# A change to a kernel

A Trainium2 kernel in Tile. Each change is traced through the code before it is run; then its result is given, and at the end why.

## The inputs

From the reference program:

~~~python
D_MODEL = 1024
BATCH = 1
SEQ = 1024
DEPTH = 2
HEAD_DIM = 64
NSA_HEADS = 8
NSA_GROUPS = 2
NSA_HPG = NSA_HEADS // NSA_GROUPS
CMP_BLOCK = 32
CMP_STRIDE = 16
CMP_HIDDEN = 256
SEL_BLOCK = 64
N_SEL = 8
WINDOW = 512
FORCE_BONUS = 1e4
DSA_HEADS = 8
IDX_HEADS = 4
IDX_DIM = 64
DSA_TOPK_MAX = 256
Q_BLOCK = 128
N_BUCKETS = 32
T5_MAX_DIST = 128
N_ATTN_HEADS = NSA_HEADS + DSA_HEADS
LRU_WIDTH = 512
LRU_BLOCKS = 8
LRU_BLOCK_DIM = LRU_WIDTH // LRU_BLOCKS
CONV_WIDTH = 4
LRU_C = 8.0
MLSTM_HEADS = 4
MLSTM_DIM = 128
MLSTM_WIDTH = MLSTM_HEADS * MLSTM_DIM
MLSTM_CHUNK = 64
PLE_DIM = 256
RMS_EPS = 1e-6
NEG = -1e30
N_EVEN = (DEPTH + 1) // 2
N_ODD = DEPTH // 2
NSA_WIDTH = NSA_HEADS * HEAD_DIM
DSA_WIDTH = DSA_HEADS * HEAD_DIM
NSA_KV = NSA_GROUPS * HEAD_DIM
ATTN_SPLITS = (NSA_WIDTH, 6 * NSA_KV, 3 * NSA_HEADS, NSA_WIDTH,
               DSA_WIDTH, HEAD_DIM, HEAD_DIM, IDX_HEADS * IDX_DIM, IDX_DIM, IDX_HEADS, DSA_WIDTH)
ATTN_IN = sum(ATTN_SPLITS)
~~~

The reference program's inputs, by name, type and shape:

~~~text
x: float32 [1, 1024, 1024]
p: float32 [2, 1, 1024, 256]
norm_g: float32 [2, 1024]
final_g: float32 [1024]
ple_w: float32 [2, 256, 1024]
ple_gate_w: float32 [2, 1024, 1024]
t5_table: float32 [32, 16]
attn_w_in: float32 [1, 1024, 3292]
attn_w_out: float32 [1, 1024, 1024]
cmp_pos_k: float32 [1, 32, 64]
cmp_w1_k: float32 [1, 2048, 256]
cmp_w2_k: float32 [1, 256, 64]
cmp_pos_v: float32 [1, 32, 64]
cmp_w1_v: float32 [1, 2048, 256]
cmp_w2_v: float32 [1, 256, 64]
rec_w_in: float32 [1, 1024, 3592]
rec_w_out: float32 [1, 1024, 1024]
lru_conv_w: float32 [1, 4, 512]
lru_conv_b: float32 [1, 512]
lru_wa: float32 [1, 8, 64, 64]
lru_ba: float32 [1, 512]
lru_wx: float32 [1, 8, 64, 64]
lru_bx: float32 [1, 512]
lru_lambda: float32 [1, 512]
mlstm_conv_w: float32 [1, 4, 1024]
mlstm_conv_b: float32 [1, 1024]
mlstm_b_i: float32 [1, 4]
mlstm_b_f: float32 [1, 4]
~~~

## The kernel

This version passes the check below. Parts that the changes do not touch are left out, as marked.

~~~python
import math
from contextlib import ExitStack
import numpy as np
import concourse.bass as bass
import concourse.tile as tile
from concourse import mybir
from concourse._compat import with_exitstack
F32 = mybir.dt.float32
F32R = mybir.dt.float32r
BF = mybir.dt.bfloat16
I32 = mybir.dt.int32
AF = mybir.ActivationFunctionType
OP = mybir.AluOpType
AX = mybir.AxisListType
S = 1024
D = 1024
KT = 8
NT = 8
BIG = 1e30
# ... lines 20 to 26 stand in the diff
def trunk_kernel(ctx: ExitStack, tc: tile.TileContext, a, out, taps=None):
# ... lines 28 to 34 stand in the diff
    def tmp(dt=F32, name="tmp", shape=(128, 1024)):
        return tmpp.tile(list(shape), dt, name=name, tag="tmp")
    def mm2(name="mm2"):
# ... lines 38 to 66 stand in the diff
    def square_sum(x, acc):
        if acc is None:
            acc = tmp(name="acc")
            A.activation(acc, x, AF.Square)
            return acc
        sq = tmp(name="sq")
        A.activation(sq, x, AF.Square)
        V.tensor_tensor(acc, acc, sq, OP.add)
        return acc
    def rstd(acc):
# ... lines 77 to 83 stand in the diff
        V.tensor_tensor(v[:, 2], v[:, 1], v[:, 1], OP.mult)
        V.tensor_tensor(v[:, 2], v[:, 2], v[:, 0], OP.mult)
        V.tensor_scalar(v[:, 2], v[:, 2], -0.5, 1.5, op0=OP.mult, op1=OP.add)
        V.tensor_tensor(v[:, 1], v[:, 1], v[:, 2], OP.mult)
        r = mm2("ps_rs")
        for t in range(NT):
            T.matmul(r[:, t * 128:(t + 1) * 128], v[:, 1, t:t + 1].to_broadcast([128, 128]), ident,
                     start=True, stop=True)
        return r
    def normed(x, g, r):
        hh, hl = [], []
        for k in range(KT):
            t = tmp(name="hn")
            V.scalar_tensor_tensor(t, x[k], gn[:, g, k:k + 1], r, op0=OP.mult, op1=OP.mult)
            h, l = big(F32R, "hh"), big(F32R, "hl")
            split(h, l, t)
            hh.append(h)
            hl.append(l)
        return hh, hl
    def weights(src, shape, hold=False):
        w = wts.tile([128, 1024], F32, name="w", tag="w")
        n = int(np.prod(shape))
        v = w[:, :n].rearrange("p (a b) -> p a b", a=shape[0])
        nc.sync.dma_start(v, src)
        wh, wl = (big(F32R, "wh"), big(F32R, "wl")) if hold else (
            wts.tile([128, 1024], F32R, name="wh", tag="wh"), wts.tile([128, 1024], F32R, name="wl", tag="wl"))
        split(wh[:, :n], wl[:, :n], w[:, :n], G)
        return (wh[:, :n].rearrange("p (a b) -> p a b", a=shape[0]),
                wl[:, :n].rearrange("p (a b) -> p a b", a=shape[0]))
    def mm3(ps, wh, wl, xh, xl, first, last):
        T.matmul(ps, wh, xh, start=first, stop=False)
        T.matmul(ps, wh, xl, start=False, stop=False)
        T.matmul(ps, wl, xh, start=False, stop=last)
    def proj(src, xh, xl, nk=KT, ps=None):
        wh, wl = weights(src, (nk, 128))
        if ps is None:
            t = mm2("ps_proj")
            ps = [t[:, :512], t[:, 512:]]
        else:
            t = None
        for c in range(2):
            sl = slice(c * 512, (c + 1) * 512)
# ... lines 126 to 139 stand in the diff
        for e in range(2):
            own, oth = slice(e * 64, e * 64 + 64), slice(64 - e * 64, 128 - e * 64)
            A.activation(dst[e][own], ps[own], AF.Copy, scale=scale)
            V.scalar_tensor_tensor(dst[e][oth], ps[own], scale, rd(dst[e][own]), op0=OP.mult, op1=OP.subtract)
    def stack_k(ps, own, kh, kl):
        oth = slice(64 - own.start, 128 - own.start)
        A.activation(kh[own], ps[own], AF.Copy)
        A.activation(kh[oth], ps[own], AF.Copy)
        V.tensor_tensor(kl[own], ps[own], rd(kh[own]), OP.subtract)
        V.tensor_tensor(kl[oth], ps[own], rd(kh[own]), OP.subtract)
    def stack_hl(ps, own, k):
# ... lines 151 to 157 stand in the diff
        stack_q(proj(a["wa"][c], hh, hl), q2, 1.0)
        qi += q2
    ps = proj(a["wa"][2], hh, hl)
    ki, kb = pair(), big(F32R, "kb")
    stack_k(ps, lo, *ki)
    stack_hl(ps, hi, kb)
    vals = l0.tile([128, NT, 5, 64], F32, name="vals")
    gate = l0.tile([128, NT, 24], F32, name="gate")
    wi = l0.tile([128, NT, 4], F32, name="wi")
    wbh, wbl = [], []
    for k in range(0, KT, 2):
        h, l = weights(a["wb"][:, k:k + 2, :], (2, 348), True)
        wbh += [h[:, 0], h[:, 1]]
        wbl += [l[:, 0], l[:, 1]]
    for t in range(NT):
        ps = mm1("ps_tok")
        sl = slice(t * 128, (t + 1) * 128)
        for k in range(KT):
            mm3(ps[:, :348], hh[k][:, sl], hl[k][:, sl], wbh[k], wbl[k], k == 0, k == KT - 1)
# ... lines 177 to 191 stand in the diff
                m = min(512, n - c)
                T.matmul(ps[:, c:c + m], qi[h][:, t * 128:(t + 1) * 128], ki[0][:, c:c + m], start=True, stop=False)
                T.matmul(ps[:, c:c + m], qi[h][:, t * 128:(t + 1) * 128], ki[1][:, c:c + m], start=False, stop=True)
            r = tmp(name="relu")
            A.activation(r[:, :n], ps[:, :n], AF.Relu)
            if h == 0:
# ... lines 198 to 216 stand in the diff
    for c in range(3):
# ... lines 218 to 230 stand in the diff
    ps = mm1("ps_bc")
    for i in range(15):
# ... lines 233 to 238 stand in the diff
    nc.scalar.dma_start(w2, a["w2"])
# ... lines 240 to 253 stand in the diff
            V.memset(b[:, :, :, 63:], 0.0)
            for g in range(2):
                k2 = src[g][:]
                win = bass.AP(tensor=k2.tensor, offset=k2.offset + q * 16, ap=[k2.ap[0], [2, 8], [16, 63]])
                V.tensor_tensor(b[:, :, g, :63], win,
                                pos[:, w, q * 8:q * 8 + 8].unsqueeze(2).to_broadcast([128, 8, 63]), OP.add)
            h, l = pair(n=("bh", "bl"))
            b = b.rearrange("p l g c -> p (l g c)")
            split(h, l, b)
            bh.append(h)
            bl.append(l)
        ps = mm1("ps_hid")
        for q in range(4):
            wh, wl = weights(a["w1"][w][:, q * 4:q * 4 + 4, :], (4, 256))
            for i in range(4):
                j = q * 4 + i
                sl = slice((j % 8) * 128, (j % 8) * 128 + 128)
                mm3(ps[:, :256], bh[j // 8][:, sl], bl[j // 8][:, sl], wh[:, i], wl[:, i], j == 0, j == 15)
        hid = tmp(name="hid", shape=(128, 256))
        A.activation(hid, ps[:, :256], AF.Sigmoid)
        V.tensor_tensor(hid, ps[:, :256], hid, OP.mult)
        pt = mm1("ps_hidt")
        for c in range(2):
            T.transpose(pt[:, c * 128:(c + 1) * 128], hid[:, c * 128:(c + 1) * 128], ident)
        hidt = tmp(name="hidt", shape=(128, 2, 128))
        A.activation(hidt.rearrange("p a b -> p (a b)"), pt[:, :256], AF.Copy)
        ps = mm1("ps_cmp")
        if w == 0:
            for c in range(2):
                T.matmul(ps[:64, :128], w2[:, 0, c, :], hidt[:, c, :], start=c == 0, stop=c == 1)
            stack_hl(ps[:, :128], lo, kcs)
        else:
            for c in range(2):
                T.matmul(ps[:, :64], hidt[:, c, :], w2[:, 1, c, :], start=c == 0, stop=c == 1)
# ... lines 288 to 341 stand in the diff
        elif vi >= 2:
            V.tensor_tensor(st[:, 3:4], st[:, 3:4], scale, OP.mult)
            A.activation(L[:, :n], L[:, :n], AF.Copy, scale=st[:, 3:4])
        else:
            V.tensor_scalar(L[:, :n], L[:, :n], st[:, 3:4], scale, op0=OP.mult, op1=OP.mult)
        return L
    def transposed(L, t, k0):
        nk = t + 1 - k0 // 128
        ps = []
        for b in range(0, nk, 4):
            m = min(4, nk - b)
            pt = psum.tile([128, 512], F32, name="ps_pt", tag="pt", bufs=2)
            for i in range(m):
                T.transpose(pt[:, i * 128:(i + 1) * 128], L[:, (b + i) * 128:(b + i + 1) * 128], ident)
            p = small.tile([128, 512], F32, name="pt", bufs=4)
            A.activation(p[:, :m * 128], pt[:, :m * 128], AF.Copy)
            ps += [p[:, i * 128:(i + 1) * 128] for i in range(m)]
        return ps
    def weighted(ps, O, h, k0, vi, last):
        rows = slice((h % 2) * 64, (h % 2) * 64 + 64)
        cols = slice((h // 2) * 128, (h // 2) * 128 + 128)
        for i, p in enumerate(ps):
# ... lines 364 to 370 stand in the diff
                         start=i == 0, stop=i == 1)
        pc = small.tile([128, 4, 64], F32, name="pc")
        st = small.tile([128, 4, 4], F32, name="stc")
        bc = lambda x: x.unsqueeze(2).to_broadcast([128, 4, 64])
        V.tensor_tensor(pc, s[:, :256].rearrange("p (h c) -> p h c", h=4),
                        biasc[:, g * 4:g * 4 + 4, 56 - 8 * t:120 - 8 * t], OP.add)
        V.tensor_reduce(st[:, 0], pc, AX.X, OP.min)
        V.tensor_tensor(pc, pc, bc(st[:, 0]), OP.subtract)
        A.activation(pc, pc, AF.Exp, scale=-1.0)
        V.scalar_tensor_tensor(pc, pc, TINY, pc, op0=OP.is_ge, op1=OP.mult)
# ... lines 381 to 387 stand in the diff
        if t >= 4:
            w = small.tile([128, 160], F32, name="imp")
            V.tensor_reduce(w[:, :64], pc.rearrange("p h c -> p c h"), AX.X, OP.add)
# ... lines 391 to 403 stand in the diff
        A.activation(p, pt[:, :256], AF.Copy)
# ... lines 405 to 455 stand in the diff
        if u.cmp is None:
            T.matmul(u.O[:, :256], zb[:, :128], zb, start=True, stop=False, skip_group_check=True)
        else:
# ... lines 459 to 476 stand in the diff
            if j < len(units):
# ... lines 478 to 487 stand in the diff
            if 0 <= b < len(units):
                i, k = units[b]
                d = ready[i].heads[k]
                pend[b] = transposed(pend[b], d["t"], d["k0"])
            c = j - ahead
            if 0 <= c:
                i, k = units[c]
# ... lines 495 to 510 stand in the diff
        V.memset(thr[:, t - 2:t - 1], 511.5 - 128 * (t + 1) if t in act_t else 255.5)
    cnt = const.tile([128, 6], F32, name="cnt")
    pre = const.tile([128, 6], I32, name="pre")
    cand = const.tile([128, 6], I32, name="cand")
    ncand = const.tile([128, 6], F32, name="ncand")
    keep = const.tile([128, 6], I32, name="keep")
    junk = l0.tile([128, 1024], BF, name="junk")
    junka = l0.tile([128, 1024], BF, name="junka")
    def count(t, thresh, op, dst):
        n = 128 * (t + 1)
        V.tensor_scalar(junk[:, :n], xs[t], thresh, None, op0=op, op1=OP.add, accum_out=dst)
    for t in range(2, NT):
# ... lines 523 to 538 left out
    V.tensor_scalar(kth, kth, TINY, None, op0=OP.is_ge)
    V.tensor_tensor(kth, kth, pre.bitcast(F32), OP.mult)
    for t in range(2, NT):
        j = slice(t - 2, t - 1)
        n = 128 * (t + 1)
        w = tmp(name="tk")
        V.tensor_scalar(w[:, :n], xs[t], kth[:, j], INF, op0=OP.is_lt, op1=OP.mult)
        V.tensor_tensor_reduce(w[:, :n], w[:, :n], xs[t], 1.0, INF, OP.add, OP.min, kth[:, j])
        count(t, kth[:, j], OP.is_gt, cnt[:, j])
        V.tensor_scalar(cnt[:, j], cnt[:, j], -1.0, 256.0, op0=OP.mult, op1=OP.add)
        V.tensor_scalar(junk[:, :n], xs[t], kth[:, j], None, op0=OP.is_equal)
        rank = tmp(name="rank")
        V.tensor_tensor_scan(rank[:, :n], junk[:, :n], zero.to_broadcast([128, n]), 0.0, op0=OP.add, op1=OP.max)
# ... lines 552 to 574 stand in the diff
        for k in range(2):
            w = tmp(name="p")
            nc.sync.dma_start(w, a["p"][l, k])
            h, q = ple.tile([128, S], F32R, name="ph", tag="p", bufs=4), ple.tile([128, S], F32R, name="pl", tag="p", bufs=4)
            split(h, q, w)
            ph.append(h)
            pl.append(q)
        xo = []
        acc = None
        for c in range(KT):
            pp = [mm1("ps_ple"), mm1("ps_ple")]
            proj(a["plew"][l, c], ph, pl, nk=2, ps=pp)
            ps = proj(a["gatew"][l, c], [h for h, _ in x1], [q for _, q in x1])
            x = big(name="xo")
            A.activation(x, ps, AF.Sigmoid)
            for i in range(2):
                V.tensor_tensor(x[:, i * 512:(i + 1) * 512], pp[i], x[:, i * 512:(i + 1) * 512], OP.mult)
            V.tensor_tensor(x, x, rd(x1[c][0]), OP.add)
            V.tensor_tensor(x, x, rd(x1[c][1]), OP.add)
            acc = square_sum(x, acc)
            xo.append(x)
        return xo, acc
    def load_x(c):
# ... lines 598 to 621 stand in the diff
    lif = l1.tile([128, NT, 8], F32, name="lif")
    for grp in range(2):
        n = 264 if grp == 0 else 256
        w8 = [], []
        for k in range(0, KT, 4 if grp else 2):
            m = 4 if grp else 2
            h, l = weights(a["rb"][:, k:k + m, 256:520] if grp == 0 else a["rb"][:, k:k + m, :256], (m, n), grp == 0)
            for i in range(m):
                w8[0].append(h[:, i])
                w8[1].append(l[:, i])
        for t in range(NT):
            ps = mm1("ps_v")
            sl = slice(t * 128, (t + 1) * 128)
            for k in range(KT):
                mm3(ps[:, :n], hh[k][:, sl], hl[k][:, sl], w8[0][k], w8[1][k], k == 0, k == KT - 1)
# ... lines 637 to 679 left out
    ps = mm1("ps_bm")
    T.matmul(ps[:, :N32], cst[:, C_TRI:C_TRI + 128], flat(lf), start=True, stop=True)
    V.tensor_copy(bm[:, 0], ps[:, :N32])
    ps = mm1("ps_m")
# ... lines 684 to 686 left out
    ps = mm1("ps_last")
# ... lines 688 to 696 left out
    V.tensor_tensor(gt[:, U], b_, m_, OP.subtract)
    V.tensor_tensor(gt[:, PREV], gt[:, U], mp, OP.add)
    V.tensor_tensor(gt[:, AS], flat(li), b_, OP.subtract)
    V.tensor_tensor(gt[:, WK], bl_, ml_, OP.subtract)
# ... lines 701 to 703 left out
    A.activation(gt[:, PREV], gt[:, PREV], AF.Exp)
    A.activation(gt[:, WK:], gt[:, WK:], AF.Exp)
    def conv(ps, c):
        x = tmp(name="conv")
        A.activation(x, ps, AF.Identity, bias=cw[:, c, 4:5], scale=cw[:, c, 3:4])
        for i in range(1, 4):
            V.scalar_tensor_tensor(x[:, i:], ps[:, :S - i], cw[:, c, 3 - i:4 - i], x[:, i:], op0=OP.mult, op1=OP.add)
        return x
# ... lines 712 to 724 stand in the diff
    hs = []
    for c in range(4):
        x = conv(proj(a["ra"][c], hh, hl), c)
        xh, xl = tmp(F32R, "xh"), tmp(F32R, "xl")
        split(xh, xl, x)
        gs = []
        for i in range(2):
            ps = mm2("ps_g")
            for j in range(2):
                sl = slice(j * 512, (j + 1) * 512)
                mm3(ps[:, sl], gws[0][:, i * 4 + c], gws[1][:, i * 4 + c], xh[:, sl], xl[:, sl], True, True)
            g = tmp(name="g")
            A.activation(g, ps, AF.Sigmoid, bias=vec[:, i, c:c + 1])
            gs.append(g)
        r, ig = gs
        V.tensor_tensor(x, x, ig, OP.mult)
        A.activation(ig, r, AF.Tanh, scale=s8[:, c:c + 1])
        A.activation(r, r, AF.Exp, scale=s8[:, c:c + 1])
        h = big(name="hs")
        A.activation(h, r, AF.Square)
        V.scalar_tensor_tensor(h, h, 1.0, ig, op0=OP.add, op1=OP.mult)
        A.activation(h, h, AF.Sqrt, scale=-1.0)
# ... lines 747 to 754 stand in the diff
        sl = slice(t * 128, (t + 1) * 128)
        col = lambda k, h: gt[:, k, t * 4 + h:t * 4 + h + 1]
        h4 = lambda x: x.rearrange("p (h e) -> p h e", h=4)
        pu = mm1("ps_u")
        for h in range(4):
            T.matmul(pu[:, h * 128:(h + 1) * 128], col(U, h).to_broadcast([128, 128]), ident, start=True, stop=True)
        e = small.tile([128, 512], F32, name="e")
        V.tensor_tensor(h4(e[:]), h4(pu[:]), cst[:, C_MLC:C_MLC + 128].unsqueeze(1).to_broadcast([128, 4, 128]), OP.add)
        for h in range(4):
            A.activation(e[:, h * 128:(h + 1) * 128], e[:, h * 128:(h + 1) * 128], AF.Exp, bias=col(AS, h))
        pS = mm1("ps_S")
        for h in range(4):
            T.matmul(pS[:, h * 128:(h + 1) * 128], qk[4 + h][:, sl], qk[h][:, sl], start=True, stop=True)
        V.tensor_tensor(e, pS, e, OP.mult)
        num = small.tile([128, 4, 129], F32, name="num")
# ... lines 770 to 793 left out
        pt = mm1("ps_ht")
        for h in range(4):
            T.transpose(pt[:, h * 128:(h + 1) * 128], num[:, h, :128], ident)
            A.activation(ht[h][:, sl], pt[:, h * 128:(h + 1) * 128], AF.Copy)
        if t < NT - 1:
            pk = mm1("ps_k")
            for h in range(4):
                T.transpose(pk[:, h * 128:(h + 1) * 128], qk[4 + h][:, sl], ident)
            kw_ = small.tile([128, 512], F32, name="kw", bufs=1)
            V.tensor_tensor(h4(kw_[:]), h4(pk[:]), gt[:, WK, t * 4:t * 4 + 4].unsqueeze(2).to_broadcast([128, 4, 128]), OP.mult)
            for p in range(2):
                pc = mm1("ps_C")
                for h in (2 * p, 2 * p + 1):
                    o = pc[:, (h % 2) * 256:(h % 2) * 256 + 129]
                    T.matmul(o, kw_[:, h * 128:(h + 1) * 128], vx[:, t, h], start=True, stop=True)
                    if t:
# ... lines 810 to 817 stand in the diff
        g = tmp(name="zg")
        A.activation(g, ps, AF.Sigmoid)
        V.tensor_tensor(g, ps, g, OP.mult)
        V.tensor_tensor(hs[c], hs[c], g, OP.mult)
    for c in range(4):
        ps = proj(a["ra"][16 + c], hh, hl)
        g = tmp(name="og")
        A.activation(g, ps, AF.Sigmoid)
        V.tensor_tensor(ht[c], ht[c], g, OP.mult)
        ps = proj(a["ra"][20 + c], hh, hl)
        g = tmp(name="zg")
        A.activation(g, ps, AF.Sigmoid)
        V.tensor_tensor(g, ps, g, OP.mult)
# ... lines 831 to 848 stand in the diff
    r2 = rstd(acc)
    for c in range(KT):
# ... lines 851 to 858 stand in the diff
    c = np.zeros((128, C_END), np.float32)
    r = np.arange(128)[:, None]
    j = np.arange(128)[None, :]
    c[:, C_ID:C_ID + 128] = r == j
    c[:, C_W:C_W + 128] = np.where(j > r, 0.0, BIG)
    c[:, C_CM:C_CM + 128] = np.where(j > r, -BIG, 0.0)
    t = np.arange(S).reshape(8, 128).T[:, :, None]
# ... lines 866 to 868 left out
    c[:, C_FORCE:C_FORCE + 128] = np.where(nb * 64 <= t, 1e4 * forced, -BIG).reshape(128, 128)
    c[:, C_ANY] = np.arange(128) >= 31
    c[:, C_TRI:C_TRI + 128] = r <= j
    c[:, C_LAST:C_LAST + 128] = r == 127
# ... lines 873 to 875 left out
    nf = np.maximum(n, 1).astype(np.float32)
# ... lines 877 to 882 left out
def _layout(i):
    o = {}
    tiles = lambda w: w.reshape(-1, 128, w.shape[-1])
# ... lines 886 to 894 left out
    cols = lambda s, n: w[:, s:s + n]
# ... lines 896 to 912 left out
    bd = np.zeros((2, 4, 2, 64, 2, 64), np.float32)
# ... lines 914 to 933 left out
~~~

## The check

Each version is built for the chip and then run in the instruction-level simulator with its race detector on. The run must end, and the outputs must be finite and agree with the reference within bounds. A version can fail by a data race, a semaphore race, a deadlock, NaN or inf, wrong values, a read of memory that it has not written, or a refusal by the build. The simulator fills memory that was never written with NaN and refuses most reads of bytes that still belong to an earlier tile. Tile gives a tile its slot at its first write; tiles of one tag take their slots in the order in which the code first writes them, while other ready work may be reordered; a deadlock over slots is found when the kernel is built.

## Change 1, to the kernel above

~~~diff
--- before.py
+++ after.py
@@ -20,7 +20,7 @@
 INF = 3e38
 TINY = 1.1754943508222875e-38
 EPS = 1e-6
-C_ID, C_W, C_CM, C_FORCE, C_ANY, C_TRI, C_LAST, C_MLC, C_END = 0, 128, 512, 640, 768, 769, 897, 1025, 1153
+C_ID, C_TRI, C_LAST, C_MLC, C_W, C_CM, C_FORCE, C_ANY, C_END = 0, 128, 256, 384, 512, 896, 1024, 1152, 1153
 def rd(ap):
     return ap.bitcast(F32)
 @with_exitstack
@@ -28,7 +28,7 @@
     nc = tc.nc
     T, V, A, G = nc.tensor, nc.vector, nc.scalar, nc.gpsimd
     const = ctx.enter_context(tc.tile_pool(name="const", bufs=1))
-    bigp = ctx.enter_context(tc.tile_pool(name="bigp", bufs=32))
+    bigp = ctx.enter_context(tc.tile_pool(name="bigp", bufs=28))
     dram = ctx.enter_context(tc.tile_pool(name="dram", bufs=1, space=bass.MemoryType.DRAM))
     def big(dt=F32, name="big", shape=(128, 1024)):
         return bigp.tile(list(shape), dt, name=name, tag="big")
@@ -38,29 +38,27 @@
         return psum.tile([128, 1024], F32, name=name, tag="mm", bufs=2)
     def mm1(name="mm1"):
         return psum.tile([128, 512], F32, name=name, tag="m1", bufs=4)
-    def tap(name, ap):
-        if taps is not None and name in taps:
-            nc.sync.dma_start(taps[name], ap)
     scopes = {}
     def enter(name, **kw):
         scopes[name] = ExitStack()
         return scopes[name].enter_context(tc.tile_pool(name=name, reuse_waits="tile", **kw))
-    def leave(name):
-        scopes.pop(name).close()
-    tmpp = enter("tmp0", bufs=3)
+    def leave(*names):
+        for n in names:
+            scopes.pop(n).close()
+    tmpp = enter("tmp0", bufs=2)
     l0 = enter("l0", bufs=1)
+    wts = enter("wts", bufs=2)
     psum = enter("ps0", bufs=1, space=bass.MemoryType.PSUM)
-    wts = enter("wts", bufs=2)
-    small = enter("small", bufs=2)
-    cst = const.tile([128, C_END], F32, name="cst")
-    nc.scalar.dma_start(cst, a["cst"])
+    small = enter("small", bufs=1)
+    cst = const.tile([128, C_W], F32, name="cst")
+    cst0 = l0.tile([128, C_END - C_W], F32, name="cst0")
     ident = cst[:, C_ID:C_ID + 128]
     gn = const.tile([128, 3, KT], F32, name="gn")
-    nc.scalar.dma_start(gn, a["gn"])
     ones = const.tile([128, 128], F32, name="ones")
     V.memset(ones, 1.0)
     zero = const.tile([128, 1], F32, name="zero")
     V.memset(zero, 0.0)
+    lo, hi = slice(0, 64), slice(64, 128)
     def split(h, l, src, eng=V):
         A.activation(h, src, AF.Copy)
         eng.tensor_tensor(l, src, rd(h), op=OP.subtract)
@@ -77,7 +75,7 @@
         ps = mm1("ps_ss")
         for t in range(NT):
             T.matmul(ps[:, t:t + 1], acc[:, t * 128:(t + 1) * 128], ones[:, :1], start=True, stop=True)
-        v = small.tile([128, 3, NT], F32, name="rs")
+        v = small.tile([128, 3, NT], F32, name="rs", bufs=1)
         V.tensor_scalar(v[:, 0], ps[:, :NT], 1.0 / D, EPS, op0=OP.mult, op1=OP.add)
         A.activation(v[:, 1], v[:, 0], AF.Sqrt)
         V.reciprocal(v[:, 1], v[:, 1])
@@ -126,14 +124,14 @@
             for k in range(nk):
                 mm3(ps[c], wh[:, k, :], wl[:, k, :], xh[k][:, sl], xl[k][:, sl], k == 0, k == nk - 1)
         return t
-    xt = []
-    acc = None
-    for k in range(KT):
-        x = big(name="x")
-        nc.sync.dma_start(x, a["x"][k])
-        acc = square_sum(x, acc)
-        xt.append(x)
-    hh, hl = normed(xt, 0, rstd(acc))
+    def halves(src, xh, xl, evac):
+        wh, wl = weights(src, (KT, 128))
+        for c in range(2):
+            ps = psum.tile([128, 512], F32, name="ps_d", tag="d", bufs=2)
+            sl = slice(c * 512, (c + 1) * 512)
+            for k in range(KT):
+                mm3(ps, wh[:, k, :], wl[:, k, :], xh[k][:, sl], xl[k][:, sl], k == 0, k == KT - 1)
+            evac(c, sl, ps)
     def pair(dt=F32R, n=("kh", "kl")):
         return big(dt, n[0]), big(dt, n[1])
     def stack_q(ps, dst, scale):
@@ -151,7 +149,18 @@
         oth = slice(64 - own.start, 128 - own.start)
         A.activation(k[own], ps[own], AF.Copy)
         V.tensor_tensor(k[oth], ps[own], rd(k[own]), OP.subtract)
-    lo, hi = slice(0, 64), slice(64, 128)
+    xt = []
+    for k in range(KT):
+        x = big(name="x")
+        (nc.sync if k % 2 == 0 else nc.scalar).dma_start(x, a["x"][k])
+        xt.append(x)
+    nc.scalar.dma_start(cst, a["cst"][:, :C_W])
+    nc.scalar.dma_start(cst0, a["cst"][:, C_W:])
+    nc.scalar.dma_start(gn, a["gn"])
+    acc = None
+    for k in range(KT):
+        acc = square_sum(xt[k], acc)
+    hh, hl = normed(xt, 0, rstd(acc))
     qi = []
     for c in range(2):
         q2 = pair(n=("qi", "qi"))
@@ -177,15 +186,11 @@
         A.activation(vals[:, t].rearrange("p a b -> p (a b)"), ps[:, :320], AF.Copy)
         A.activation(gate[:, t], ps[:, 320:344], AF.Sigmoid)
         V.tensor_scalar(wi[:, t], ps[:, 344:348], 0.0625, None, op0=OP.mult)
-    xs_home = {}
+    xall = l0.tile([128, 4224], F32, name="xall")
     xs = {}
     for t in range(2, NT):
         n = 128 * (t + 1)
-        if t == 4:
-            xs[t] = xs_home[2][:, 384:1024]
-        else:
-            xs_home[t] = big(name="xs")
-            xs[t] = xs_home[t][:, :n]
+        xs[t] = xall[:, 64 * t * (t + 1) - 384:64 * t * (t + 1) - 384 + n]
         for h in range(4):
             ps = mm2("ps_idx")
             for c in range(0, n, 512):
@@ -198,19 +203,15 @@
                 V.tensor_scalar(xs[t], r[:, :n], wi[:, t, 0:1], None, op0=OP.mult)
             else:
                 V.scalar_tensor_tensor(xs[t], r[:, :n], wi[:, t, h:h + 1], xs[t], op0=OP.mult, op1=OP.add)
-        V.tensor_tensor(xs[t][:, n - 128:], xs[t][:, n - 128:], cst[:, C_CM:C_CM + 128], OP.add)
-    for t in range(2, NT):
-        tap("xs%d" % t, xs[t])
-    tap("vals", vals.rearrange("p a b c -> p (a b c)"))
-    tap("gate", gate.rearrange("p a b -> p (a b)"))
-    tb = small.tile([97, 3, 16], F32, name="tb", bufs=1)
-    tbb = small.tile([97, 16], BF, name="tbb", bufs=1)
-    tbp = small.tile([96, 16], BF, name="tbp", bufs=1)
+        V.tensor_tensor(xs[t][:, n - 128:], xs[t][:, n - 128:], cst0[:, C_CM - C_W:C_CM - C_W + 128], OP.add)
+    tb = small.tile([97, 3, 16], F32, name="tb")
+    tbb = small.tile([97, 16], BF, name="tbb")
+    tbp = small.tile([96, 16], BF, name="tbp")
     for c in range(3):
         nc.scalar.dma_start(tb[c * 32:c * 32 + 32, 0], a["t5"])
         nc.scalar.dma_start(tb[c * 32:c * 32 + 32, 1], bass.AP(
             tensor=a["t5"].tensor, offset=a["t5"].offset + 31 * 16, ap=[[0, 32], [1, 16]]))
-    ohb = small.tile([97, 383], BF, name="ohb", bufs=1)
+    ohb = small.tile([97, 383], BF, name="ohb")
     nc.gpsimd.dma_start(ohb, a["oh"])
     V.memset(tbb[96:97], BIG)
     V.tensor_tensor(tb[:96, 2], tb[:96, 1], tb[:96, 0], OP.subtract)
@@ -218,13 +219,16 @@
         V.tensor_copy(tbp, tb[:96, 2])
         V.tensor_copy(tbb[c * 32:c * 32 + 32], tbp[c * 32:c * 32 + 32])
         V.tensor_tensor(tb[:96, 2], tb[:96, 2], tbp, OP.subtract)
-    biasn = l0.tile([128, 16, 256], F32, name="biasn")
+    bd = dram.tile([4, 128, 4, 256], F32, name="bd")
+    biasn = small.tile([128, 16, 256], F32, name="biasn")
     for b in range(8):
         ps = mm1("ps_b")
         for i in range(32):
             j = b * 32 + i
             T.matmul(ps[:, i * 16:(i + 1) * 16], ohb[:, 255 - j:383 - j], tbb, start=True, stop=True)
         A.activation(biasn[:, :, b * 32:(b + 1) * 32], ps.rearrange("p (j h) -> p h j", h=16), AF.Copy)
+    for g in range(4):
+        nc.sync.dma_start(bd[g], biasn[:, g * 4:g * 4 + 4])
     biasc = l0.tile([128, 8, 120], F32, name="biasc")
     G.memset(biasc[:, :, :48], 0.0)
     G.memset(biasc[:, :, 63:], BIG)
@@ -233,6 +237,40 @@
         c = i - 8
         T.matmul(ps[:, i * 16:(i + 1) * 16], ohb[:, 96 - 16 * c:224 - 16 * c], tbb, start=True, stop=True)
     A.activation(biasc[:, :, 48:63], ps[:, :240].rearrange("p (j h) -> p h j", h=16)[:, :8], AF.Copy)
+    qd = dram.tile([4, NT, 64, 2, 4, 128], F32, name="qd")
+    zd = dram.tile([8, 128, S], F32, name="zd")
+    od = dram.tile([8, 128, S], F32, name="od")
+    kvc = []
+    for w in range(2):
+        ps = proj(a["wa"][3 + w], hh, hl)
+        src = []
+        for g in range(2):
+            own = slice(g * 64, g * 64 + 64)
+            k2 = big(name="kc2")
+            A.activation(k2[lo], ps[own], AF.Copy)
+            V.tensor_copy(k2[hi, :1023], ps[own, 1:])
+            src.append(k2)
+        kvc.append(src)
+    ks, kw = [], []
+    for c, dst in ((5, ks), (6, kw)):
+        ps = proj(a["wa"][c], hh, hl)
+        for own in (lo, hi):
+            k = big(F32R, "ksw")
+            stack_hl(ps, own, k)
+            dst.append(k)
+    def store_q(c, q2, t0, n):
+        for i in range(2):
+            for e in range(2):
+                nc.sync.dma_start(qd[c // 2, t0:t0 + n, :, i, (c % 2) * 2 + e, :].rearrange("t d q -> d t q"),
+                                  rd(q2[i][e * 64:e * 64 + 64, :n * 128]).rearrange("d (t q) -> d t q", t=n))
+    def evac_q(ps, q2):
+        A.activation(q2[0], ps, AF.Copy, scale=-0.125)
+        V.scalar_tensor_tensor(q2[1], ps, -0.125, rd(q2[0]), op0=OP.mult, op1=OP.subtract)
+    for c in range(4):
+        ps = proj(a["wa"][7 + c], hh, hl)
+        q2 = [tmp(F32R, "qst") for _ in range(2)]
+        evac_q(ps, q2)
+        store_q(c, q2, 0, NT)
     pos = small.tile([128, 2, 16], F32, name="pos", bufs=1)
     nc.scalar.dma_start(pos, a["pos"])
     w2 = l0.tile([128, 2, 2, 64], F32, name="w2")
@@ -240,14 +278,7 @@
     kcs = l0.tile([128, 128], F32R, name="kcs")
     vc2 = l0.tile([128, 2, 64], F32, name="vc2")
     for w in range(2):
-        ps = proj(a["wa"][3 + w], hh, hl)
-        src = []
-        for g in range(2):
-            own = slice(g * 64, g * 64 + 64)
-            k2 = big(name="kc2")
-            A.activation(k2[lo], ps[own], AF.Copy)
-            A.activation(k2[hi, :1023], ps[own, 1:], AF.Copy)
-            src.append(k2)
+        src = kvc[w]
         bh, bl = [], []
         for q in range(2):
             b = tmp(name="blk").rearrange("p (l g c) -> p l g c", l=8, g=2)
@@ -288,54 +319,36 @@
             for g in range(2):
                 A.activation(vc2[lo, g], ps[g * 64:g * 64 + 64, :64], AF.Copy)
                 A.activation(vc2[hi, g], ps[g * 64:g * 64 + 64, :64], AF.Copy)
-    ks, kw = [], []
-    for c, dst in ((5, ks), (6, kw)):
-        ps = proj(a["wa"][c], hh, hl)
-        for own in (lo, hi):
-            k = big(F32R, "ksw")
-            stack_hl(ps, own, k)
-            dst.append(k)
-    qd = dram.tile([4, NT, 64, 2, 4, 128], F32, name="qd")
-    zd = dram.tile([8, 128, S], F32, name="zd")
-    for c in range(8):
-        ps = proj(a["wa"][7 + c], hh, hl)
-        q2 = [tmp(F32R, "qst") for _ in range(2)]
-        A.activation(q2[0], ps, AF.Copy, scale=-0.125)
-        V.scalar_tensor_tensor(q2[1], ps, -0.125, rd(q2[0]), op0=OP.mult, op1=OP.subtract)
-        for i in range(2):
-            for e in range(2):
-                nc.sync.dma_start(qd[c // 2, :, :, i, (c % 2) * 2 + e, :].rearrange("t d q -> d t q"),
-                                  rd(q2[i][e * 64:e * 64 + 64]).rearrange("d (t q) -> d t q", t=NT))
-    for c in range(8):
-        ps = proj(a["wa"][15 + c], hh, hl)
-        sg = tmp(name="sg")
-        A.activation(sg, ps, AF.Sigmoid)
-        V.tensor_tensor(sg, ps, sg, OP.mult)
-        nc.sync.dma_start(zd[c], sg)
-    leave("small")
-    leave("wts")
-    leave("ps0")
+    leave("small", "ps0")
     small = enter("att", bufs=2)
     psum = enter("ps1", bufs=1, space=bass.MemoryType.PSUM)
-    wm = cst[:, C_W:C_W + 384]
+    wm = cst0[:, :384]
     zb = small.tile([128, 256], BF, name="zb", bufs=1)
     V.memset(zb, 0.0)
-    yh, yl = {}, {}
     def scores(t, h, q, keys, k0, far, near, scale, vi):
         n = 128 * (t + 1) - k0
         nf = max(0, 128 * (t - 1) - k0)
-        s = psum.tile([128, 1024], F32, name="ps_s", tag="s", bufs=2)
+        L = big(name="L")
+        st = small.tile([128, 4], F32, name="st", bufs=8)
+        prev = INF
+        k = 0
         for c in range(0, n, 512):
             m = min(512, n - c)
+            s = psum.tile([128, 512], F32, name="ps_s", tag="s", bufs=3)
             for i in range(2):
-                T.matmul(s[:, c:c + m], q[:, i, h, :], keys[:, k0 + c:k0 + c + m], start=i == 0, stop=i == 1)
-        L = big(name="L")
-        st = small.tile([128, 4], F32, name="st", bufs=8)
-        if nf:
-            V.tensor_tensor_reduce(far(L[:, :nf]), far(s[:, :nf]), far(None), 1.0, INF, OP.add, OP.min, st[:, 0:1])
-        V.tensor_tensor_reduce(L[:, nf:n], s[:, nf:n], near, 1.0, st[:, 0:1] if nf else INF, OP.add, OP.min,
-                               st[:, 1:2])
-        A.activation(L[:, :n], L[:, :n], AF.Exp, bias=st[:, 1:2], scale=-1.0, accum_out=st[:, 2:3])
+                T.matmul(s[:, :m], q[:, i, h, :], keys[:, k0 + c:k0 + c + m], start=i == 0, stop=i == 1)
+            for x, y in ((c, min(nf, c + m)), (max(nf, c), c + m)):
+                if x >= y:
+                    continue
+                if x < nf:
+                    pen, view = far(x, y)
+                else:
+                    pen, view = near[:, x - nf:y - nf], lambda v: v
+                V.tensor_tensor_reduce(view(L[:, x:y]), view(s[:, x - c:y - c]), pen, 1.0, prev, OP.add, OP.min,
+                                       st[:, k:k + 1])
+                prev = st[:, k:k + 1]
+                k = 1 - k
+        A.activation(L[:, :n], L[:, :n], AF.Exp, bias=prev, scale=-1.0, accum_out=st[:, 2:3])
         V.reciprocal(st[:, 3:4], st[:, 2:3])
         if scale is None:
             V.tensor_scalar(L[:, :n], L[:, :n], st[:, 3:4], None, op0=OP.mult)
@@ -364,7 +377,7 @@
             T.matmul(O[rows, cols], vals[:, k0 // 128 + i, vi, :], p, start=False, stop=last and i == len(ps) - 1,
                      skip_group_check=True)
     def compressed(g, t, q):
-        s = psum.tile([128, 512], F32, name="ps_c", tag="c", bufs=1)
+        s = psum.tile([128, 512], F32, name="ps_c", tag="s", bufs=3)
         for h in range(4):
             for i in range(2):
                 T.matmul(s[:, h * 64:(h + 1) * 64], q[:, i, h, :], kcs[:, g * 64:(g + 1) * 64],
@@ -381,7 +394,7 @@
         V.tensor_reduce(st[:, 1], pc, AX.X, OP.add)
         V.reciprocal(st[:, 2], st[:, 1])
         if t == 0:
-            V.tensor_scalar(st[:, 2], st[:, 2], cst[:, C_ANY:C_ANY + 1], None, op0=OP.mult)
+            V.tensor_scalar(st[:, 2], st[:, 2], cst0[:, C_ANY - C_W:C_ANY - C_W + 1], None, op0=OP.mult)
         V.tensor_tensor(pc, pc, bc(st[:, 2]), OP.mult)
         V.scalar_tensor_tensor(pc, pc, TINY, pc, op0=OP.is_ge, op1=OP.mult)
         sel = None
@@ -391,13 +404,13 @@
             imp = w[:, 64:80]
             V.tensor_reduce(imp, w[:, :64].rearrange("p (b c) -> p b c", c=4), AX.X, OP.add)
             V.tensor_tensor(imp[:, 1:], imp[:, 1:], w[:, 3:63:4], OP.add)
-            V.tensor_tensor(imp, imp, cst[:, C_FORCE + 16 * t:C_FORCE + 16 * t + 16], OP.add)
+            V.tensor_tensor(imp, imp, cst0[:, C_FORCE - C_W + 16 * t:C_FORCE - C_W + 16 * t + 16], OP.add)
             V.max(w[:, 80:88], imp)
             V.match_replace(w[:, 96:112], w[:, 80:88], imp, -INF)
             sel = w[:, 112:128]
             V.tensor_scalar(sel, w[:, 96:112], -2e38, BIG, op0=OP.is_gt, op1=OP.mult)
         V.tensor_tensor(pc, pc, bc(gate[:, t].rearrange("p (h b) -> p h b", b=3)[:, g * 4:g * 4 + 4, 0]), OP.mult)
-        pt = psum.tile([128, 512], F32, name="ps_ct", tag="c", bufs=1)
+        pt = psum.tile([128, 512], F32, name="ps_ct", tag="pt", bufs=2)
         for i in range(2):
             T.transpose(pt[:, i * 128:(i + 1) * 128], pc[:, 2 * i:2 * i + 2].rearrange("p h c -> p (h c)"), ident)
         p = small.tile([128, 256], F32, name="pct")
@@ -405,51 +418,52 @@
         return p, sel
     class Block:
         pass
+    bias = {}
     def prepare(g, t):
         u = Block()
         u.g, u.t = g, t
         n = 128 * (t + 1)
         nf = max(0, 128 * (t - 1))
         nn = n - nf
+        if g not in bias:
+            bias[g] = big(name="bias", shape=(128, 4, 256))
+            nc.sync.dma_start(bias[g], bd[g])
         q = big(F32R, "q", (128, 2, 4, 128))
         for e in range(2):
             nc.gpsimd.dma_start(q[e * 64:e * 64 + 64], qd[g, t])
-        u.z = small.tile([128, 2, 128], F32, name="z", bufs=2)
-        for i in range(2):
-            nc.sync.dma_start(u.z[:, i], zd[2 * g + i, :, t * 128:(t + 1) * 128])
-        u.heads = []
         u.cmp = None
         blocks = lambda x: x.rearrange("p (b c) -> p b c", c=64)
+        same = lambda v: v
         if g < 2:
             u.cmp, sel = compressed(g, t, q)
+        u.heads = []
+        more = []
         for h in range(4):
-            near = biasn[:, g * 4 + h, 256 - nn:]
+            near = bias[g][:, h, 256 - nn:]
             if g < 2:
                 mul = lambda b: gate[:, t, (g * 4 + h) * 3 + b:(g * 4 + h) * 3 + b + 1]
                 k0 = max(0, t - 4) * 128
                 w0 = 0 if t >= 4 else 128
-                win = dict(t=t, h=h, q=q, keys=kw[g], k0=k0, near=near, scale=mul(2), vi=2 + g,
-                           far=lambda x, w0=w0, m=nf - k0: x if x is not None else wm[:, w0:w0 + m])
+                u.heads.append(dict(t=t, h=h, q=q, keys=kw[g], k0=k0, near=near, scale=mul(2), vi=2 + g,
+                                    far=lambda x, y, w0=w0: (wm[:, w0 + x:w0 + y], same)))
                 if sel is None:
-                    far = lambda x: x if x is not None else zero.to_broadcast([128, nf])
+                    far = lambda x, y: (zero.to_broadcast([128, y - x]), same)
                 else:
-                    nm = small.tile([128, 256], F32, name="nm", bufs=6)
+                    nm = small.tile([128, 256], F32, name="nm", bufs=4)
                     G.tensor_tensor(blocks(nm[:]), blocks(near),
                                     sel[:, nf // 64:n // 64].unsqueeze(2).to_broadcast([128, 4, 64]), op=OP.add)
                     near = nm
-                    far = lambda x: (blocks(x) if x is not None else
-                                     sel[:, :nf // 64].unsqueeze(2).to_broadcast([128, nf // 64, 64]))
-                u.heads.append(win)
-                u.heads.append(dict(t=t, h=h, q=q, keys=ks[g], k0=0, near=near, scale=mul(1), vi=g, far=far))
+                    far = lambda x, y: (sel[:, x // 64:y // 64].unsqueeze(2).to_broadcast([128, (y - x) // 64, 64]),
+                                        blocks)
+                more.append(dict(t=t, h=h, q=q, keys=ks[g], k0=0, near=near, scale=mul(1), vi=g, far=far))
             else:
                 if t >= 2:
-                    nm = small.tile([128, 256], F32, name="nm", bufs=6)
+                    nm = small.tile([128, 256], F32, name="nm", bufs=4)
                     G.tensor_tensor(nm, near, xs[t][:, nf:n], op=OP.add)
                     near = nm
                 u.heads.append(dict(t=t, h=h, q=q, keys=kb, k0=0, near=near, scale=None, vi=4,
-                                    far=lambda x: x if x is not None else xs[t][:, :nf]))
-        if g < 2:
-            u.heads = u.heads[0::2] + u.heads[1::2]
+                                    far=lambda x, y: (xs[t][:, x:y], same)))
+        u.heads += more
         return u
     def begin(u):
         u.O = psum.tile([128, 512], F32, name="ps_o", tag="o", bufs=1)
@@ -459,18 +473,14 @@
             for e in (lo, hi):
                 T.matmul(u.O[e, :256], vc2[e, u.g, :], u.cmp[e, :], start=True, stop=False, skip_group_check=True)
     def finish(u):
-        y = small.tile([128, 256], F32, name="y")
-        V.tensor_tensor(y, u.O[:, :256], u.z.rearrange("p a b -> p (a b)"), OP.mult)
-        sl = slice(u.t * 128, (u.t + 1) * 128)
+        o = small.tile([128, 2, 128], F32, name="o")
+        V.tensor_copy(o.rearrange("p a b -> p (a b)"), u.O[:, :256])
         for i in range(2):
-            split(yh[2 * u.g + i][:, sl], yl[2 * u.g + i][:, sl], y[:, i * 128:(i + 1) * 128])
+            nc.sync.dma_start(od[2 * u.g + i, :, u.t * 128:(u.t + 1) * 128], o[:, i])
     def attention(groups):
         order = [(g, t) for g in groups for t in range(NT)]
-        units = []
+        units = [(i, k) for i, (g, t) in enumerate(order) for k in range(8 if g < 2 else 4)]
         ready = {}
-        for i, gt_ in enumerate(order):
-            for k in range(8 if gt_[0] < 2 else 4):
-                units.append((i, k))
         ahead, mid = 3, 1
         pend = {}
         for j in range(len(units) + ahead):
@@ -478,10 +488,7 @@
                 i, k = units[j]
                 if i not in ready:
                     ready[i] = prepare(*order[i])
-                if k == 0 and i + 1 < len(order):
-                    pass
-                d = ready[i].heads[k]
-                pend[j] = scores(**d)
+                pend[j] = scores(**ready[i].heads[k])
                 if k == 1 and i + 1 < len(order):
                     ready[i + 1] = prepare(*order[i + 1])
             b = j - ahead + mid
@@ -495,16 +502,17 @@
                 u = ready[i]
                 d = u.heads[k]
                 if k == 0:
-                    if u.g not in opened:
-                        opened.add(u.g)
-                        for e in range(2):
-                            yh[2 * u.g + e], yl[2 * u.g + e] = pair(n=("yh", "yl"))
                     begin(u)
                 weighted(pend.pop(c), u.O, d["h"], d["k0"], d["vi"], k == len(u.heads) - 1)
                 if k == len(u.heads) - 1:
                     finish(u)
-    opened = set()
     attention((0, 1))
+    for c in range(4, 8):
+        def evac(i, sl, ps):
+            q2 = [tmp(F32R, "qst", (128, 512)) for _ in range(2)]
+            evac_q(ps, q2)
+            store_q(c, q2, i * 4, 4)
+        halves(a["wa"][7 + c], hh, hl, evac)
     act_t = (2, 5, 7)
     thr = const.tile([128, 6], F32, name="thr")
     for t in range(2, NT):
@@ -552,23 +560,38 @@
         V.scalar_tensor_tensor(rank[:, :n], rank[:, :n], cnt[:, j], junk[:, :n], op0=OP.is_le, op1=OP.mult)
         V.scalar_tensor_tensor(xs[t], xs[t], kth[:, j], rank[:, :n], op0=OP.is_gt, op1=OP.add)
         V.tensor_scalar(xs[t], xs[t], -1.0, -BIG, op0=OP.add, op1=OP.mult)
-        tap("mb%d" % t, xs[t])
     attention((2, 3))
     for c in range(8):
-        tap("yh%d" % c, rd(yh[c]))
-        tap("yl%d" % c, rd(yl[c]))
-    leave("ps1")
-    leave("att")
-    leave("l0")
-    leave("tmp0")
+        def evac(i, sl, ps):
+            g = tmp(name="zg", shape=(128, 512))
+            A.activation(g, ps, AF.Tanh, scale=0.5)
+            V.scalar_tensor_tensor(g, g, 1.0, ps, op0=OP.add, op1=OP.mult)
+            nc.sync.dma_start(zd[c, :, sl], g)
+        halves(a["wa"][15 + c], hh, hl, evac)
+    leave("ps1", "att", "wts", "l0", "tmp0")
     psum = enter("ps2", bufs=1, space=bass.MemoryType.PSUM)
+    wts = enter("wts", bufs=2)
+    tmpp = enter("tmp1", bufs=4)
+    x1p = enter("x1p", bufs=8)
+    ple = enter("ple", bufs=1)
+    small = enter("small", bufs=2)
+    yh, yl = [], []
+    for c in range(KT):
+        o, z = tmp(name="o"), tmp(name="z")
+        nc.sync.dma_start(o, od[c])
+        nc.scalar.dma_start(z, zd[c])
+        V.scalar_tensor_tensor(o, o, 0.5, z, op0=OP.mult, op1=OP.mult)
+        h, l = pair(n=("yh", "yl"))
+        split(h, l, o)
+        yh.append(h)
+        yl.append(l)
     def sub_layer_end(l, y, xin):
         x1 = []
         for c in range(KT):
             xr = xin(c)
             ps = proj(a["wo"][l, c], *y)
             V.tensor_tensor(xr, ps, xr, OP.add)
-            p2 = pair(n=("x1h", "x1l"))
+            p2 = big(F32R, "x1h"), x1p.tile([128, S], F32R, name="x1l", tag="x1l")
             split(*p2, xr)
             x1.append(p2)
         ph, pl = [], []
@@ -598,24 +621,17 @@
         t = tmp(name="xr")
         nc.sync.dma_start(t, a["x"][c])
         return t
-    tmpp = enter("tmp1", bufs=4)
-    wts = enter("wts", bufs=2)
-    ple = enter("ple", bufs=1)
-    small = enter("small", bufs=2)
-    cols = lambda d: [d[c] for c in range(KT)]
-    x2, acc = sub_layer_end(0, (cols(yh), cols(yl)), load_x)
-    for c in range(8):
-        tap("x2_%d" % c, x2[c])
+    x2, acc = sub_layer_end(0, (yh, yl), load_x)
     r1 = rstd(acc)
     xd = dram.tile([KT, 128, S], F32, name="xd")
     for c in range(KT):
         nc.sync.dma_start(xd[c], x2[c])
     hh, hl = normed(x2, 1, r1)
-    for n in ("small", "ple", "wts", "tmp1"):
-        leave(n)
+    leave("small", "ple", "x1p", "tmp1", "wts")
     l1 = enter("l1", bufs=1)
     tmpp = enter("tmp2", bufs=3)
     wts = enter("wts", bufs=2)
+    qkp = enter("qkp", bufs=6)
     small = enter("small", bufs=2)
     vx = l1.tile([128, NT, 4, 129], F32, name="vx")
     G.memset(vx[:, :, :, 128:], 1.0)
@@ -712,13 +728,11 @@
     qk = []
     for c in (0, 4, 1, 5, 2, 6, 3, 7):
         x = conv(proj(a["ra"][4 + c], hh, hl), 4 + c)
-        o = big(name="qk")
+        o = qkp.tile([128, S], F32, name="qk", tag="qk") if len(qk) < 6 else big(name="qk")
         A.activation(o, x, AF.Sigmoid)
         V.scalar_tensor_tensor(o, x, 128 ** -0.5 if c >= 4 else 1.0, o, op0=OP.mult, op1=OP.mult)
         qk.append((c, o))
     qk = dict(qk)
-    for c in range(8):
-        tap("qk%d" % c, qk[c])
     s8 = softplus_of_minus(vec[:, 2], 4, "spl")
     V.tensor_scalar(s8, s8, -8.0, None, op0=OP.mult)
     gws = weights(a["gates"].rearrange("p a b c -> p (a b) c"), (8, 128), True)
@@ -747,8 +761,6 @@
         V.tensor_tensor(x, x, h, OP.mult)
         V.tensor_tensor_scan(h, r, x, 0.0, op0=OP.mult, op1=OP.add)
         hs.append(h)
-    for c in range(4):
-        tap("hs%d" % c, hs[c])
     C = l1.tile([128, 4, 129], F32, name="C")
     ht = [big(name="ht") for _ in range(4)]
     for t in range(NT):
@@ -810,8 +822,6 @@
                         V.scalar_tensor_tensor(C[:, h], C[:, h], col(KEEP, h), o, op0=OP.mult, op1=OP.add)
                     else:
                         V.tensor_copy(C[:, h], o)
-    for c in range(4):
-        tap("ht%d" % c, ht[c])
     y = hs + ht
     for c in range(4):
         ps = proj(a["ra"][12 + c], hh, hl)
@@ -831,18 +841,17 @@
         V.tensor_tensor(ht[c], ht[c], g, OP.mult)
     yp = []
     for c in range(8):
-        tap("y1_%d" % c, y[c])
         p2 = pair(n=("y1h", "y1l"))
         split(*p2, y[c])
         yp.append(p2)
-    for n in ("small", "wts", "tmp2", "l1"):
-        leave(n)
+    leave("small", "qkp", "wts", "tmp2", "l1")
     def load_x2(c):
         t = tmp(name="xr")
         nc.sync.dma_start(t, xd[c])
         return t
+    wts = enter("wts", bufs=2)
     tmpp = enter("tmp3", bufs=4)
-    wts = enter("wts", bufs=2)
+    x1p = enter("x1p", bufs=8)
     ple = enter("ple", bufs=1)
     small = enter("small", bufs=2)
     x4, acc = sub_layer_end(1, ([h for h, _ in yp], [l for _, l in yp]), load_x2)
@@ -851,8 +860,7 @@
         t = tmp(name="out")
         V.scalar_tensor_tensor(t, x4[c], gn[:, 2, c:c + 1], r2, op0=OP.mult, op1=OP.mult)
         nc.sync.dma_start(out[c], t)
-    for n in ("ps2", "small", "ple", "wts", "tmp3"):
-        leave(n)
+    leave("small", "ple", "x1p", "tmp3", "wts", "ps2")
 _NAMES = ["x", "p", "gn", "cst", "oh", "t5", "wa", "wb", "w1", "w2", "pos", "wo", "plew", "gatew",
           "ra", "rb", "convc", "convd", "gates", "vecs"]
 def _constants():
~~~

### Trace

1. Hunks, in order:
- Constant columns are renumbered. `cst` keeps columns 0..511 and the new `cst0` in l0 takes 512..1152.
- bigp goes from 32 to 28 slots. tap is removed and leave takes several names. tmp0 goes from 3 to 2 buffers and small from 2 to 1.
- `halves` is added, with PSUM tag "d". x loads alternate between two queues.
- The xs views move to `xall`. biasn moves to small and spills to the DRAM tile bd.
- The kc2, ks, kw and first q projections move earlier. The second copy of k2 moves to VectorE.
- scores works by 512-column chunks on tag "s" with 3 buffers. compressed shares "s" and "pt".
- prepare reloads bias. finish stores to od. The second q half and the z projections run late through `halves`.
- x1l moves to x1p and six qk tiles move to qkp. The pools are re-entered in another order.

2. Constants. C_ID 0, C_TRI 128, C_LAST 256 and C_MLC 384 end at 512 = C_W, and all four are read from `cst`. C_W 512..895 is `cst0[:, :384]`. C_CM 896 is offset 384, C_FORCE 1024 is offset 512, and C_ANY 1152 is offset 640 of 641. `_constants` writes by the same names. Closed.

3. xall. The start is 64t(t+1)-384: t=2 gives 0 with n=384, t=3 gives 384 with n=512, t=4 gives 896, and t=7 gives 3200 with n=1024, ending at 4224. The views are disjoint and exact.

4. SBUF bytes per partition during small:
- const about 2900 (cst 2048, gn 96, ones 512, six small tiles); bigp 28*4096 = 114688; tmp0 8192; wts 6*4096 = 24576.
- l0: cst0 2592, vals 10240, gate 768, wi 128, xall 16896, biasc 3840, w2 1024, kcs 512, vc2 512, junk and junka 4096, in all 40608.
- small: rs 96, tb 192, tbb and tbp 64, ohb 768, biasn 16384, pos 128, in all 17632.
The sum is 208596 against about 208 KiB (224 KiB less the 16 KiB scratch that the Trainium skill's SBUF page gives). With att instead: zb 512, st 256, pt 8192, pc 2048, stc 128, imp 1280, pct 2048, nm 4096, o 2048, in all 20608, so 211572. It fits on the printed lines, with about 1,200 bytes left.

5. PSUM. ps0 has mm 2*2 banks plus m1 4 = 8. ps1 has s 3 + pt 2 + o 1 + d 2 = 8. ps2 keeps the first layout. All fit.

6. Does the smaller bigp hold every tile that must live together? The first phase: 8 x tiles are read by square_sum and normed, and normed makes hh 8 and hl 8. That is at most 24, under 28, and each x tile frees once normed has read it.

7. Next come the index operands. `q2 = pair(n=("qi", "qi"))` runs for c=0 and 1, so 4 tiles. `ki, kb = pair(), big(F32R, "kb")` adds 3. hh and hl stay live, since the wa[3..] and later projections read them up to `halves(a["wa"][15 + c], ...)`. Live: 16+4+2+1 = 23, which leaves 5 slots.

8. Then `for k in range(0, KT, 2): h, l = weights(a["wb"]..., (2, 348), True)`. With hold=True each call makes `big(F32R, "wh"), big(F32R, "wl")`. Calls: k=0 makes 24 and 25, k=2 makes 26 and 27, k=4 makes 28 and 29, k=6 makes 30 and 31. At 32 slots all 31 stand; at 28 the wl of k=4 and both tiles of k=6 find no slot. The count of 31 agrees with the old constant, since it fits 32 with one spare.

9. Can one of the 28 be released before those three are written?
- The wb tiles 24..28 are read by `mm3(ps[:, :348], ..., wbh[k], wbl[k], ...)` for every t from 0 to 7. Token tile t=0 needs k=4 and then k=6 before its group ends, and t=7 reads wbh[0] again. With 4 m1 banks, t=4 cannot open until an earlier group ends and is evacuated. So no wb tile frees.
- hh and hl are read by the same loop and by later projections. They stay.
- kb is read by the group 2 and 3 scores. It stays.
- qi and ki are last read by the index matmuls for t=7, which follow in the code. Could these be pulled ahead, as ready work may be?

10. Index loop by hand: t=2, h=0 runs `T.matmul(ps..., qi[h]..., ki[0]...)` into one of 2 mm slots, then Relu into a tmp slot. Then `V.tensor_scalar(xs[t], r[:, :n], wi[:, t, 0:1], ...)` reads wi[:, 2]. That is written by `V.tensor_scalar(wi[:, t], ps[:, 344:348], ...)` from the t=2 token group, which needs wbh[6] and wbl[6]. Without it the relu tile is never consumed. tmp0 has 2 slots, so two relu tiles fill them, two more mm tiles fill PSUM, and the loop stops at about the fourth product. The readers for t=7 are never reached, so every qi and ki tile stays held.

11. The circle is closed: wl of k=4 waits for a big slot; the nearest slot waits for the t=7 index matmuls; those wait for mm and tmp slots; those wait for wi; wi waits for the token matmuls; those wait for wb at k=4 and 6. Moving xs from big to xall does not help, as its tiles were first written after this point.

12. Remaining places, briefly:
- kc2: the window reaches 16+14+992 = 1022 and the copy writes `:1023`. Closed.
- `V.tensor_copy(k2[hi, :1023], ps[own, 1:])` has one PSUM input, legal for VectorE.
- scores: for t=7, nf=768, the chunks give (0,512), (512,768), (768,1024). The minimum carries through st columns 0, 1, 0 and each call reads the other column. For the window k0=384, nf=384: (0,384), (384,512), (512,640), near sliced at 0..128 and 128..256. Sound.
- z: tanh(x/2)+1 times ps, then 0.5, equals the silu product. od covers all 8 rows by 2g+i.
- store_q halves: i*4 with n=4 covers t 0..7 of 512 columns.

13. Forecast. The access patterns and arithmetic checked hold, and the space sums fit. The 31 simultaneously needed tiles of tag "big" against 28 slots stop the first part of the program on every schedule, and the slot cycle should be found when the kernel is built, as a deadlock.

Verdict before the run: it deadlocks (chance of passing: 4 in 100).

### Result

The version deadlocked.

~~~text
DeadlockException: Deadlock detected!
Tile ps_tok_526 (needed by I-527, InstMatmult from kernel.py::112) is waiting for a slot of tag 'm1' of pool 'ps0' (bufs=4); all of that tag's slots are held by ps_tok_414, ps_tok_442, ps_tok_470, ps_tok_498.
Tile w_1144 (needed by I-1145, InstDMACopy from kernel.py::105) is waiting for a slot of tag 'w' (without tag= or offset=, a tile's tag is its name) of pool 'wts' (bufs=2); all of that tag's slots are held by w_402, w_408.
Tile wl_405 (needed by I-407, InstTensorTensor from kernel.py::64) is waiting for a slot of tag 'big' of pool 'bigp' (bufs=28); all of that tag's slots are held by hh_155, hh_161, hh_167, hh_173, hh_179, hh_185, hh_191, hh_197, hl_156, hl_162, hl_168, hl_174, hl_180, hl_186, hl_192, hl_198, kb_380, kh_378, kl_379, qi_201, qi_202, qi_262, qi_263, wh_392, wh_398, wh_404, wl_393, wl_399.
Tile relu_654 (needed by I-655, InstActivation from kernel.py::201) is waiting for a slot of tag 'tmp' of pool 'tmp0' (bufs=2); all of that tag's slots are held by relu_642, relu_648.
Tile ps_idx_664 (needed by I-665, InstMatmult from kernel.py::198) is waiting for a slot of tag 'mm' of pool 'ps0' (bufs=2); all of that tag's slots are held by ps_idx_651, ps_idx_657.
If the tiles on a line above must be live at the same time, raise bufs= for their tag or give some of them another tag.
  line 937, in kernel: with tile.TileContext(nc) as tc:
~~~

## Trying a fix

Steps 8 to 11 of the trace found this circle. The message's 28 holders of tag 'big' are 16 hh and hl, seven kb, kh, kl and qi, and five of the eight wb tiles; wl_405 is the k=4 tile. The token product needs none of the seven, so it can go first.

~~~diff
--- before.py
+++ after.py
@@ -162,13 +162,4 @@
         acc = square_sum(xt[k], acc)
     hh, hl = normed(xt, 0, rstd(acc))
-    qi = []
-    for c in range(2):
-        q2 = pair(n=("qi", "qi"))
-        stack_q(proj(a["wa"][c], hh, hl), q2, 1.0)
-        qi += q2
-    ps = proj(a["wa"][2], hh, hl)
-    ki, kb = pair(), big(F32R, "kb")
-    stack_k(ps, lo, *ki)
-    stack_hl(ps, hi, kb)
     vals = l0.tile([128, NT, 5, 64], F32, name="vals")
     gate = l0.tile([128, NT, 24], F32, name="gate")
@@ -187,4 +178,13 @@
         A.activation(gate[:, t], ps[:, 320:344], AF.Sigmoid)
         V.tensor_scalar(wi[:, t], ps[:, 344:348], 0.0625, None, op0=OP.mult)
+    qi = []
+    for c in range(2):
+        q2 = pair(n=("qi", "qi"))
+        stack_q(proj(a["wa"][c], hh, hl), q2, 1.0)
+        qi += q2
+    ps = proj(a["wa"][2], hh, hl)
+    ki, kb = pair(), big(F32R, "kb")
+    stack_k(ps, lo, *ki)
+    stack_hl(ps, hi, kb)
     xall = l0.tile([128, 4224], F32, name="xall")
     xs = {}
~~~

The token loop now holds 16 + 8 = 24 big tiles and the index loop 16 + 7 = 23, with no space added. Later peaks in code order are 27 or 28: the compression blocks wait for earlier ones to free, and attention reaches 21 + 2 bias + 2 q + 3 L = 28. The main risks are that exact fit and the space of l1 with qkp, whose tiles are partly left out. Chance of passing: 75 in 100.

The patched version passed the check.

The patched version passed, though not run on a chip. The pass confirms that this order fits 28 slots and that no second fault stops it; it shows neither the later peaks nor the l1 space sum singly. The patch cures the fault for the check and keeps every line of the change. It gives up the freedom to write all seven index tiles before the token loop. Three more `big` tiles, 12288 bytes, would exceed the about 1,200 bytes that step 4 finds left beside att, while bigp is still open.

## Why change 1 failed

The deciding rule is the task's: a tile takes its slot at its first write, in code order within a tag, so tiles live together need as many slots as there are tiles. Before the change `bufs=32` protected these lines, one slot above their 31. In the patched order four of the seven index tiles fit beside the 24, and the other three wait for wb tiles that the token loop can now free.

On a chip. The build stops while the instructions are being ordered, so no program exists and nothing reaches a chip.

The trace in hindsight. The forecast was right. Steps 7 and 8 decided it: 23 live tiles plus 8 make 31 against 28. Steps 9 and 10 hold as well: the token loop stops at its fifth PSUM tile, and the index loop stops at two relu tiles and two mm tiles. Step 4's sums recount to 208596 and 211572, given its rounded 2900 for const. Its six small tiles are a miscount: the printed lines have seven (`zero`, `thr`, `cnt`, `pre`, `cand`, `ncand` and `keep`), which makes 2880 bytes, and `kth` comes from left-out lines. The patched version keeps the pools of steps 4 and 5, so it settles that the space fits, and its pass in the simulator bears out the access patterns and arithmetic of step 12. The trace named no second fault, and none showed.

To carry over. When a change lowers `bufs` of a tag shared by long-lived tiles, count the tiles of that tag live together at each phase, including held weights, and check whether the readers that would free a slot themselves wait for the tile that lacks one.
